# A change to a kernel

A Trainium2 kernel in raw Bass. Each change is traced through the code before it is run; then its result is given, and at the end why.

## The inputs

From the reference program:

~~~python
D_MODEL = 1024
BATCH = 1
SEQ = 256
DEPTH = 1
FOX_HEADS = 8
FOX_HEAD_DIM = 128
FOX_WIDTH = FOX_HEADS * FOX_HEAD_DIM
FOX_BLOCK = 128
GDN_HEADS = 8
GDN_HEAD_K = 128
GDN_HEAD_V = 128
GDN_K_WIDTH = GDN_HEADS * GDN_HEAD_K
GDN_V_WIDTH = GDN_HEADS * GDN_HEAD_V
GDN_CONV = 4
GDN_CONV_CH = 2 * GDN_K_WIDTH + GDN_V_WIDTH
GDN_CHUNK = 64
D_FF = 2816
FFN_CONV = 3
EPS = 1e-6
IN_SIZES = (FOX_WIDTH, FOX_WIDTH, FOX_WIDTH, FOX_HEADS,
            GDN_K_WIDTH, GDN_K_WIDTH, GDN_V_WIDTH, GDN_HEADS, GDN_HEADS, GDN_V_WIDTH,
            D_MODEL, D_MODEL)
D_IN = sum(IN_SIZES)
DEPTH_2 = 4
N_MIXERS = 3
D_FF_2 = 4 * D_MODEL
RMS_EPS = 1e-6
Q_BLOCK = 128
N_BUCKETS = 32
MAX_DISTANCE = 128
N_BIAS_HEADS = 16
A_HEADS = 16
A_HEAD_DIM = 64
IDX_HEADS = 8
IDX_DIM = 64
TOPK_MAX = 256
A_IN = A_HEADS * A_HEAD_DIM + 2 * A_HEAD_DIM + IDX_HEADS * IDX_DIM + IDX_DIM + IDX_HEADS
B_HEADS = 16
B_KV_HEADS = 4
B_HEAD_DIM = 64
WINDOW = 128
C_HEADS = 16
C_Q_RANK = 256
C_KV_RANK = 128
def setup_inputs(seed=0):
    out = dict(first_inputs(seed))
    for name, value in second_inputs(seed + 1).items():
        if name != "x":
            out[name + "_2"] = value
    return out
def setup_inputs(seed=0):
    import zlib
    import numpy as np
    out = dict(_drawn_inputs(seed))
    spreads = {}
    factors = {'a_q_gain_2': 8.0,
     'a_k_gain_2': 8.0,
     'b_q_gain_2': 8.0,
     'b_k_gain_2': 8.0,
     'c_q_a_gain_2': 8.0,
     'c_kv_a_gain_2': 7.903,
     'c_q_gain_2': 8.0,
     'c_k_gain_2': 8.0}
    for name, (base, spread) in spreads.items():
        noise = np.random.default_rng([zlib.crc32(name.encode()), seed]).standard_normal(out[name].shape)
        drawn = base * np.exp(spread * noise) if base else spread * noise
        out[name] = __import__('jax').numpy.asarray(drawn.astype(out[name].dtype))
    for name, factor in factors.items():
        out[name] = (out[name] * factor).astype(out[name].dtype)
    return out
~~~

## The kernel

This version passes the check below. Parts that the changes do not touch are left out, as marked.

~~~python
from contextlib import ExitStack
import numpy as np
import concourse.bass as bass
from concourse import mybir
P = 128
F32 = mybir.dt.float32
F32R = mybir.dt.float32r
I32 = mybir.dt.int32
ALU = mybir.AluOpType
ACT = mybir.ActivationFunctionType
AX = mybir.AxisListType.X
S = 256
NT = S // P
D = 1024
KD = D // P
EPS = 1e-6
RAW, SPL = 8, 4
CHUNK = 1024
COLS = 512
# ... lines 20 to 26 left out
BUCKETS, MAX_DIST = 32, 128
# ... lines 28 to 31 left out
    half = BUCKETS // 2
# ... lines 33 to 44 left out
def build(nc, x, norm_mix, w_in, fox_f_bias, gdn_conv_w, gdn_a_log, gdn_dt_bias, gdn_norm,
# ... lines 46 to 52 left out
    with ctx:
# ... lines 54 to 58 left out
        def sem(name):
            if name not in sems:
                sems[name] = ctx.enter_context(nc.semaphore("s_" + name))
            return sems[name]
# ... lines 63 to 65 left out
        wh = sb("wh", [P, SPL, CHUNK], F32R)
        wl = sb("wl", [P, SPL, CHUNK], F32R)
        X = sb("X", [P, NT, D])
        hTh = sb("hTh", [P, KD, S], F32R)
        hTl = sb("hTl", [P, KD, S], F32R)
        uTh = sb("uTh", [P, 4, S], F32R)
        uTl = sb("uTl", [P, 4, S], F32R)
        hid = sb("hid", [P, NT * COLS])
# ... lines 74 to 86 left out
        mhalf = sb("mhalf", [P, 64])
        lg_t = sb("lg", [P, 6, LGW])
        pts_t = sb("pts", [P, 4, 3 * P])
        def slot(n, width=SLOT, off=0):
            return A[:, n * SLOT + off:n * SLOT + off + width]
        UP = psum("UP", [P, 2 * COLS])
        AC = psum("AC", [P, 4 * COLS])
        TP = psum("TP", [P, 2 * COLS])
        def up(t, w=COLS):
            return UP[:, t * COLS:t * COLS + w]
        def acc(n, w=COLS, off=0):
            return AC[:, n * COLS + off:n * COLS + off + w]
# ... lines 99 to 103 left out
        def small(n):
            small_top[0] += n
            assert small_top[0] <= SMALL
            return sm[:, small_top[0] - n:small_top[0]]
        bias_table = nc.dram_tensor("bias_table", [AH, 3 * P], F32).ap()
        row_src = []
        def gain_rows(view, n, half=False):
            first = sum(r[1] for r in row_src)
# ... lines 112 to 148 left out
        items = []
# ... lines 150 to 158 left out
        def two_blocks(view, c0, k_tiles=KD):
            return [add_block(column_block(view, k_tiles, c0 + j * COLS, COLS)) for j in range(2)]
        def add_ffn(f):
# ... lines 162 to 181 left out
            tail = dn_chunks(n - 1)
# ... lines 183 to 196 left out
        it_ffn = [add_ffn(0)]
        layer_blocks = []
        for layer in range(layers):
# ... lines 200 to 237 left out
        split_done = sem("split_done")
        spl_free = sem("spl_free")
# ... lines 240 to 243 left out
        T_STAGES = []
# ... lines 245 to 249 left out
        O_GDN, G_FOX, G_GDN, Y_SUM = 4, 3, 5, 2
# ... lines 251 to 253 left out
        t_ffn = [add_t(Xv, g_ffn)]
        t_mix = []
        for layer in range(layers):
# ... lines 257 to 260 left out
        for layer in range(layers):
# ... lines 262 to 264 left out
        stage_of = {it: n for n, it in first_item.items()}
        whole = (t_in1,)
        rms_order = [t_in1, t_ffn[0], "final"] + [n for n in normed if n > t_ffn[0]]
        t_ready = sem("t_ready")
        t_done = sem("t_done")
        t_high = sem("t_high")
        t_split = sem("t_split")
        ss_done = sem("ss_done")
# ... lines 273 to 282 stand in the diff
        conv_step = sem("conv_step")
        gate_done = sem("gate_done")
        prod_done = sem("prod_done")
        fm_blocks = blk_gqkv + blk_fqk
# ... lines 287 to 295 left out
        def a_core():
            def half(h):
# ... lines 298 to 304 left out
        def b_core():
            def half(h):
# ... lines 307 to 336 left out
        LT = (slice(0, P), slice(P + 1, 3 * P + 1))
# ... lines 338 to 394 left out
        def small_loads(sp):
# ... lines 396 to 401 left out
            for dst, src in ((rc_bias[:, 0:8], fox_f_bias[0]), (rc_bias[:, 8:16], gdn_dt_bias[0]),
                             (rc_alog, gdn_a_log[0]), (rc_gdn, gdn_norm[0]), (rc_cq, c_q_gain_2[0]),
                             (rc_ck, c_k_gain_2[0]), (rc_sink, b_sinks_2[0])):
                sp.dma_start(dst, src.partition_broadcast(P)).then_inc(sem("rowc_in"), 16)
            sp.dma_start(posi[:, :], positions_2[0].rearrange("(t p) -> p t", p=P), allow_slow_non_contiguous=True)\
              .then_inc(sem("rowc_in"), 16)
        def ready(engine, n, half=1):
            if n == t_in1:
                engine.wait_ge(sem("x_in"), 16)
            elif n == t_gdn:
                engine.wait_ge(t_ready, 1)
            elif n == t_y:
                engine.wait_ge(t_ready, 2 + half)
            elif n in t_mix:
                engine.wait_ge(t_ready, 4 + 2 * t_mix.index(n) + half)
# ... lines 417 to 422 left out
        def item_chunks(it):
            kind, c0 = items[it][0:2]
            return range(c0, c0 + (len(items[it][2]) if kind == "block" else 4))
        def accumulated(engine, it):
            kind, c0 = items[it][0:2]
            engine.wait_ge(spl_free, c0 + (len(items[it][2]) if kind == "block" else 8 * items[it][3]))
        def rms_index(n):
            return rms_order.index(n)
        def delta_rule_act(act, A_, link, read_gate):
# ... lines 432 to 434 left out
            A_(ge[:, :, 16:24], gx[:, :, 16:24], ACT.Exp, scale=-1.0).then_inc(sem("g_exp"), 1)
# ... lines 436 to 927 left out
        def latent_pe(pe, M, transposes, b, block_mm):
# ... lines 929 to 939 left out
            for n in range(16):
# ... lines 941 to 944 left out
                dst = AC if n % 2 == 0 else TP
# ... lines 946 to 950 left out
        def _(sp):
            sp.dma_start(Xv, x[0].rearrange("(t p) d -> p t d", p=P)).then_inc(sem("x_in"), 16)
            def load(c, j=None, it=0):
                if c >= RAW:
                    sp.wait_ge(split_done, c - RAW + 1 + (8 * it if j is not None else 0))
                for off, w, src in chunks[c].pieces:
                    dst = raw_view(c)[:, :, off:off + w]
                    sp.dma_start(dst, src).then_inc(raw_in(c), 16)
            def ffn_load(c, f, up_, k, it):
# ... lines 960 to 965 left out
                elif f == 0:
                    kk, b = divmod(k, 2)
                    wd = w_down[0].rearrange("(i k p) n -> p i k n", p=P, k=2)
                    sp.dma_start(raw_view(c), wd[:, bass.ds(it, 1), kk, b * COLS:(b + 1) * COLS]).then_inc(raw_in(c), 16)
# ... lines 970 to 972 left out
                else:
                    kk, b = divmod(k, 2)
# ... lines 975 to 977 left out
            first = True
            for item in items:
                if item[0] == "block":
                    for c in range(item[1], item[1] + len(item[2])):
                        load(c)
                    if first:
                        first = False
                        small_loads(sp)
                        at = 0
                        for view, n, half in row_src[1:]:
                            for h in range(2 if half else 1):
                                dst = stage1[at:at + n, 64 * h:64 * h + 64] if half else stage1[at:at + n, :]
                                sp.dma_start(dst, view).then_inc(sem("rows_in"), 16)
                            at += n
                else:
                    _, c0, f, n = item
# ... lines 994 to 1003 left out
            for cb in range(2):
                upto(sp, "t_ready", 4 + 2 * layers + cb)
                cols = slice(cb * COLS, (cb + 1) * COLS)
                sp.dma_start(rows_out[:, :, cols], X[:, :, cols]).then_inc(sem("out_done"), 16)
            sp.wait_ge(sem("out_done"), 32)
        @block.scalar
        def _(act):
            A_ = act.activation
            chain = [0]
            def link(ins):
                chain[0] += 1
                ins.then_inc(sem("act_chain"), 1)
                act.wait_ge(sem("act_chain"), chain[0])
            def high(c, it=None):
                if it is None:
                    act.wait_ge(raw_in(c), arrive[c])
                    if c >= SPL:
                        act.wait_ge(spl_free, c - SPL + 1)
                else:
                    act.wait_ge(raw_in(c), it * per_iteration(arrive, c) + arrive[c])
                    act.wait_ge(spl_free, it * 8 + (c - SPL + 1))
                A_(wh[:, c % SPL, 0:size(c)], raw[:, c % RAW, 0:size(c)], ACT.Copy).then_inc(high_done, 1)
# ... lines 1026 to 1039 left out
            def read_block(it, dst, w, scale=None, func=ACT.Copy, square=None):
# ... lines 1041 to 1045 left out
                if square:
                    for t in range(NT):
                        to, src = square(t)
# ... lines 1049 to 1054 left out
            def sum_squares(n):
                if T_STAGES[n][1] is None:
                    return
                ready(act, n)
                square_rows(rms_index(n))
            def square_rows(q):
# ... lines 1061 to 1064 left out
                last.then_inc(ss_done, 1)
            def scaled(n):
                if T_STAGES[n][1] is not None:
                    act.wait_ge(r_done, rms_index(n) + 1)
            def high_half(n, half):
                gain = T_STAGES[n][1]
                act.wait_ge(t_done, 2 * n + half + 1)
                for quarter in range(2):
                    k0 = 4 * half + 2 * quarter
                    if gain is None:
                        last = A_(hTh[:, k0:k0 + 2, :], tpb(quarter).rearrange("p (k s) -> p k s", s=S), ACT.Copy)
                    else:
                        for k in range(2):
                            last = A_(hTh[:, k0 + k, :], tpb(quarter, S, k * S), ACT.Copy,
                                      scale=gains[:, gain + k0 + k:gain + k0 + k + 1])
                    last.then_inc(t_high, 1)
            def fox_core():
                for i in range(H1 // 2 + 3):
                    if i < H1 // 2:
                        for h in (2 * i, 2 * i + 1):
                            act.wait_ge(m_done, h + 1)
                            for t in range(NT):
                                cols = lg_t[:, h % 6, LT[t]]
# ... lines 1088 to 1091 left out
                    if 2 <= i < H1 // 2 + 2:
                        for h in (2 * i - 4, 2 * i - 3):
# ... lines 1094 to 1096 left out
                            A_(pts_t[:, h % 4, :], tpb(h % 2, 3 * P), ACT.Copy).then_inc(pe_done, 1)
                    if i >= 3:
                        for h in (2 * i - 6, 2 * i - 5):
                            act.wait_ge(pv_done, h + 1)
                            A_(hTh[:, h, :], acc(h % 2, S), ACT.Copy).then_inc(fh_done, 1)
            def att_core(n):
                hb, pb = AH * n, PAIRS * n
                seg = LTS if att_list[n].get("sink") else LT
                for i in range(PAIRS + 3):
                    if i < PAIRS:
                        for h in (2 * i, 2 * i + 1):
                            act.wait_ge(max_done, hb + h + 1)
                            for t in range(NT):
                                cols = lg_t[:, h % 6, seg[t]]
# ... lines 1111 to 1114 left out
                    if 2 <= i < PAIRS + 2:
                        if i >= 4:
                            act.wait_ge(ov_done, pb + i - 3)
                        for h in (2 * i - 4, 2 * i - 3):
                            act.wait_ge(tr_done, hb + h + 1)
                            A_(pts_t[:, h % 4, :], tpb(h % 2, 3 * P), ACT.Copy).then_inc(ev_done, 1)
                    if i >= 3:
                        act.wait_ge(ov_done, pb + i - 2)
                        A_(hTh[:, i - 3, :], acc((i - 3) % 2, S), ACT.Copy).then_inc(oh_done, 1)
# ... lines 1124 to 1134 stand in the diff
                        high(c0 + 4)
                        high_half(stage_of[it], 1)
                        sum_squares(stage_of[it])
                        high(c0 + 5)
                        high(c0 + 6)
                        scaled(stage_of[it])
                        act.wait_ge(spl_free, c0 + 4)
                        hidden_rows(lambda t: acc(2 + t))
                        high(c0 + 7)
                    else:
                        act.wait_ge(spl_free, used)
                        hidden_rows(up)
                        if nxt:
# ... lines 1148 to 1162 stand in the diff
                        else:
                            high(dn + k)
                body(0, None, True)
# ... lines 1166 to 1171 stand in the diff
            high_half(t_in1, 0)
            def feature_block(m):
                if m >= 2:
                    act.wait_ge(ft_done, m - 1)
                read_block(fm_blocks[m], lambda t: tk(m)[:, t, :], COLS, r_tok)
            def silu(m):
                act.wait_ge(fm_done, m + 1)
                part = slot(m // 2, 1024, (m % 2) * 1024)
                A_(part, part, ACT.Silu).then_inc(silu_done, 1)
# ... lines 1181 to 1211 left out
            act.wait_ge(t_ready, 5)
            square_rows(2)
            for layer in range(layers):
# ... lines 1215 to 1217 left out
                else:
# ... lines 1219 to 1226 left out
                    if kind == 0:
                        for h in range(8):
# ... lines 1229 to 1231 left out
                            A_(LG[:, h % 2, :], up(h % 2, 3 * P), ACT.Relu, scale=0.125)\
                                .then_inc(sem("ir_done"), 1)
                    gq = g_aq + lb if kind == 0 else g_bq
                    for half in range(2):
                        upto(act, "qt_done", 2 * SI[layer] + half + 1)
                        src = TP[:, :] if half == 0 else AC[:, 2 * COLS:4 * COLS]
                        A_(slot(4, 1024, 1024 * half), src, ACT.Copy, scale=gains[:, gq:gq + 1])\
                            .then_inc(sem("qc_done"), 1)
# ... lines 1240 to 1246 stand in the diff
            chain = [0]
            def link(ins):
                chain[0] += 1
                ins.then_inc(sem("pool_chain"), 1)
                pool.wait_ge(sem("pool_chain"), chain[0])
# ... lines 1252 to 1279 left out
                link(pool.memset(view, 1.0))
                select(view, -w, [[-2 * w, n], [0, w]], 1, 0.0)
                select(view, 2 * w - 1, [[2 * w, n], [0, w]], -1, 0.0)
            pool.nop().then_inc(sem("const_done"), 1)
            def rms(q):
# ... lines 1285 to 1290 stand in the diff
                link(pool.tensor_tensor(ss, ss, mhalf[:, 0:NT], ALU.pow))
                pool.tensor_tensor(r_tok, r_tok, ss, ALU.mult).then_inc(r_done, 1)
            rms(0)
            pool.wait_ge(sem("rel_built"), 1)
            pool.dma_start(bias_table, stage_bt).then_inc(sem("bias_out"), 16)
            upto(pool, "nr_in", 1)
            pool.tensor_tensor(nr, nr, mhalf[:, 0:32], ALU.pow).then_inc(sem("nr_done"), 1)
# ... lines 1298 to 1324 left out
            pool.tensor_tensor(oss, oss, mhalf[:, 0:16], ALU.pow).then_inc(sem("ro_done"), 1)
            pool.wait_ge(t_ready, 1)
# ... lines 1327 to 1337 left out
            pool.wait_ge(t_split, 4 * t_y + 4)
            pool.wait_ge(sem("bias_out"), 16)
            load_bias(0)
            pool.dma_start(slot(2, D), norm_final.partition_broadcast(P)).then_inc(sem("nf_in"), 16)
# ... lines 1342 to 1344 left out
            for layer in range(layers):
# ... lines 1346 to 1350 left out
                if kind == 2:
# ... lines 1352 to 1354 left out
                    pool.tensor_tensor(lat_ss, lat_ss, mhalf[:, 0:4], ALU.pow).then_inc(sem("lr_done"), 1)
                    for n in range(2):
                        upto(pool, "h3_in", n + 1)
                        pool.tensor_tensor(hss[:, 32 * n:32 * n + 32], hss[:, 32 * n:32 * n + 32], mhalf[:, 0:32],
                                           ALU.pow).then_inc(sem("h3_done"), 1)
                else:
# ... lines 1361 to 1372 left out
                    for h in range(AH):
# ... lines 1374 to 1379 left out
                                pool.tensor_copy(lg_t[:, h % 6, c:c + 1], nsink[:, h:h + 1])
                        pool.tensor_tensor(BM[:, h % 2, 0:P], BIAS[:, h, P:S], mask[:, 0:P], ALU.add)
                        pool.tensor_tensor(BM[:, h % 2, P:3 * P], BIAS[:, h, :], mask[:, P:3 * P], ALU.add)\
                            .then_inc(bm_done, 1)
# ... lines 1384 to 1394 stand in the diff
            chain = [0]
            def link(ins):
                chain[0] += 1
                ins.then_inc(sem("dve_chain"), 1)
                dve.wait_ge(sem("dve_chain"), chain[0])
            def rest(c, it=None):
                dve.wait_ge(high_done, c + 1 if it is None else it * 8 + (c + 1))
                n = size(c)
                V.tensor_tensor(wl[:, c % SPL, 0:n], raw[:, c % RAW, 0:n], wh[:, c % SPL, 0:n].bitcast(F32),
                                ALU.subtract).then_inc(split_done, 1)
            def ahead(it, between=None):
                if it < len(items):
                    cs_ = list(item_chunks(it))
                    for i, c in enumerate(cs_):
                        rest(c)
# ... lines 1410 to 1416 stand in the diff
                            between()
                        if i == 0 and it - 1 in stage_of and items[it - 1][0] == "block":
                            low_half(stage_of[it - 1], 1)
                            if it - 1 == after_final:
                                final_norm()
            def final_norm():
                dve.wait_ge(r_done, 3)
                upto(dve, "nf_in", 16)
                for half in range(2):
                    cols = slice(half * COLS, (half + 1) * COLS)
# ... lines 1427 to 1430 left out
            def low_half(n, half):
                gain = T_STAGES[n][1]
                for quarter in range(2):
                    k0 = 4 * half + 2 * quarter
                    dve.wait_ge(t_high, 4 * n + 2 * half + quarter + 1)
                    if gain is None:
                        last = V.tensor_tensor(hTl[:, k0:k0 + 2, :], tpb(quarter).rearrange("p (k s) -> p k s", s=S),
                                               hTh[:, k0:k0 + 2, :].bitcast(F32), ALU.subtract)
                    else:
                        for k in range(2):
                            last = V.scalar_tensor_tensor(hTl[:, k0 + k, :], tpb(quarter, S, k * S),
                                                          gains[:, gain + k0 + k:gain + k0 + k + 1],
                                                          hTh[:, k0 + k, :].bitcast(F32), ALU.mult, ALU.subtract)
                    last.then_inc(t_split, 1)
            def fox_core():
                for i in range(H1 // 2 + 3):
# ... lines 1447 to 1467 left out
                    if i >= 3:
                        for h in (2 * i - 6, 2 * i - 5):
                            dve.wait_ge(fh_done, h + 1)
                            V.tensor_tensor(hTl[:, h, :], acc(h % 2, S), hTh[:, h, :].bitcast(F32),
                                            ALU.subtract).then_inc(o_done, 1)
            def att_core(n):
# ... lines 1474 to 1476 left out
                for i in range(PAIRS + 3):
# ... lines 1478 to 1502 left out
                    if i >= 3:
                        dve.wait_ge(oh_done, pb + i - 2)
                        V.tensor_tensor(hTl[:, i - 3, :], acc((i - 3) % 2, S), hTh[:, i - 3, :].bitcast(F32),
                                        ALU.subtract).then_inc(ol_done, 1)
            def ffn(f, it):
                n, b = it_n[f], it_base[f]
                c0 = items[it][1]
                cv = slot(0, 1024).rearrange("p (k s) -> p k s", s=S)
                fc = fconvw[:, :, :]
                def conv(j, static):
                    def w(tap, k):
                        tile = (k // 2) * 22 + k % 2
                        if static is None:
                            return fc[:, tap, bass.ds(j * 2 + tile, 1)]
                        return fc[:, tap, 2 * static + tile:2 * static + tile + 1]
                    dve.wait_ge(ut_done, j + (b + 1))
                    for tap in (2, 1, 0):
                        d = 2 - tap
                        for k in range(4):
                            src = TP[:, k * S:(k + 1) * S - d]
                            if tap == 2:
                                last = V.tensor_scalar(cv[:, k, :], src, w(tap, k), None, ALU.mult)
                            else:
                                last = V.scalar_tensor_tensor(cv[:, k, d:S], src, w(tap, k), cv[:, k, d:S],
                                                              ALU.mult, ALU.add)
                        last.then_inc(conv_step, 1)
                        dve.wait_ge(conv_step, j * 3 + (3 * b + 3 - tap))
                def body(j, nxt, begin=False):
                    if nxt:
                        for k in range(4):
# ... lines 1533 to 1550 stand in the diff
                        else:
                            rest(c0 + 8 * (n - 1) + 4 + k)
                body(0, True, True)
# ... lines 1554 to 1563 stand in the diff
                    g = gid(it)
                    accumulated(dve, it)
                    for t in range(NT):
                        v = X[:, t, j * COLS:(j + 1) * COLS]
                        last = V.tensor_tensor(v, v, bank(g, t), ALU.add)
                    last.then_inc(blk_free(g), 1)
                for j, it in enumerate(blocks):
                    ahead(it + 1, lambda: add(j, it))
            upto(dve, "gt_done", 1)
            V.tensor_copy(gains[:, 0:KD], up(0, KD)).then_inc(sem("gains_done"), 1)
# ... lines 1574 to 1576 left out
            def conv4(m):
                dve.wait_ge(ft_done, m + 1)
                dst = slot(m // 2, 1024, (m % 2) * 1024).rearrange("p (k s) -> p k s", s=S)
                for tap in (3, 2, 1, 0):
                    d = 3 - tap
                    for k in range(4):
                        w = convw[:, tap * 24 + 4 * m + k:tap * 24 + 4 * m + k + 1]
                        src = TP[:, k * S:(k + 1) * S - d]
# ... lines 1585 to 1645 left out
            last.then_inc(t_ready, 1)
# ... lines 1647 to 1656 left out
            for n, (blocks, gate, gated) in enumerate(((blk_bf, G_FOX, blk_gf), (blk_bg, G_GDN, blk_gg))):
                for j, it in enumerate(blocks):
# ... lines 1659 to 1662 left out
                    for t in range(NT):
                        cols = slice(j * COLS, (j + 1) * COLS)
                        dst = tok(Y_SUM)[:, t, cols] if n == 0 else tok(gate)[:, t, cols]
                        last = V.tensor_tensor(dst, tok(gate)[:, t, cols], bank(g, t), ALU.mult)
                    last.then_inc(blk_free(g), 1)
                    if n == 1:
                        evacuated(dve, it)
                        V.tensor_tensor(tok(Y_SUM)[:, :, cols], tok(Y_SUM)[:, :, cols], tok(gate)[:, :, cols],
                                        ALU.add).then_inc(t_ready, 1)
            upto(dve, "x_again", 16)
            residual_blocks(blk_wo)
# ... lines 1674 to 1680 stand in the diff
                if kind == 2:
                    latent_dve(dve, V, link, b, ahead)
                else:
# ... lines 1684 to 1693 stand in the diff
        @block.tensor
        def _(pe):
            M = pe.matmul
            second_half = [None]
            att_wait = [None]
            def use(c, it, outs, lh, ll, k0, first, last):
                pe.wait_ge(split_done, c + 1 if it is None else it * 8 + (c + 1 - 8))
                ch = chunks[c]
                w_hi = wh[:, c % SPL, 0:size(c)].rearrange("p (k n) -> p k n", k=ch.nk)
                w_lo = wl[:, c % SPL, 0:size(c)].rearrange("p (k n) -> p k n", k=ch.nk)
                for k in range(ch.nk):
                    if second_half[0] is not None and lh is hTh and (k0 + k) % 2 == 0:
                        pe.wait_ge(t_split, second_half[0] + (k0 + k) // 2 + 1)
                        if k0 + k == KD - 2:
                            second_half[0] = None
                    if att_wait[0] is not None:
                        pe.wait_ge(att_wait[0][0], att_wait[0][1] + k0 + k + 1)
                        if k0 + k == KD - 1:
                            att_wait[0] = None
                    for t in range(NT):
                        a_hi = lh[:, k0 + k, t * P:(t + 1) * P]
                        a_lo = ll[:, k0 + k, t * P:(t + 1) * P]
# ... lines 1716 to 1721 stand in the diff
                if n is not None:
                    if n in whole:
                        stage_half(n, 0)
                        if n == t_in1:
                            upto(pe, "mix_in", 16)
                            transposes([(up(0, KD), stage0[0:KD, :])], sem("gt_done"))
                            upto(pe, "gains_done", 1)
                    hidden(n)
                _, c0, cs_, g = items[it]
                if g >= 2:
                    pe.wait_ge(blk_free(g), g // 2)
                k0 = k_first
# ... lines 1734 to 1741 left out
            def transposes(pairs, signal):
# ... lines 1743 to 1745 left out
                last.then_inc(signal, 1)
            def stage_half(n, half):
                src = T_STAGES[n][0]
                ready(pe, n, half)
                if half == 1:
                    pe.wait_ge(t_split, 4 * n + 2)
                transposes([(TP[:, k * S + t * P:k * S + (t + 1) * P],
                             src[:, t, (4 * half + k) * P:(4 * half + k + 1) * P])
                            for k in range(4) for t in range(NT)], t_done)
            def hidden(n):
                second_half[0] = 4 * n
            def fox_core():
                for i in range(H1 // 2 + 3):
                    if i < H1 // 2:
                        for h in (2 * i, 2 * i + 1):
                            if h >= 2:
                                pe.wait_ge(m_done, h - 1)
                            dst = acc(2 + h % 2, 3 * P)
# ... lines 1764 to 1789 left out
            def att_core(n):
                c = att_list[n]
                hb, pb = AH * n, PAIRS * n
                for i in range(PAIRS + 3):
# ... lines 1794 to 1807 left out
                    if i >= 3:
# ... lines 1809 to 1812 left out
                        dst = lambda h: AC[64 * (h % 2):64 * (h % 2) + 64, (p % 2) * COLS:(p % 2) * COLS + S]
# ... lines 1814 to 1819 left out
            def ffn(f, it):
                n, b = it_n[f], it_base[f]
                c0 = items[it][1]
                ups = [up(t) for t in range(NT)]
                def up_mm(c, j, outs=ups, mid=None, at=None):
                    for k in range(4):
                        use(c + k, j, outs, hTh, hTl, 2 * k, k == 0, k == 3)
                        if k == at:
                            mid()
# ... lines 1829 to 1845 stand in the diff
                hidden(stage_of[it])
                up_mm(c0, None, [acc(2 + t) for t in range(NT)], lambda: stage_half(stage_of[it], 1), 0)
                up_mm(c0 + 4, None, ups, lambda: transpose_hidden(0), 1)
                pe.wait_ge(ul_done, b + 1)
                dn_mm(c0 + 8, None, True, False)
                transpose_hidden(1)
                with pe.Fori(2, n) as j:
                    up_mm(c0 + 4, j)
                    pe.wait_ge(ul_done, j + b)
                    dn_mm(c0 + 8, j, False, False)
# ... lines 1856 to 1861 stand in the diff
                if m >= 1:
                    pe.wait_ge(fm_done, m)
                transposes([(TP[:, k * S + t * P:k * S + (t + 1) * P], tk(m)[:, t, k * P:(k + 1) * P])
                            for k in range(4) for t in range(NT)], ft_done)
            for m in range(6):
# ... lines 1867 to 1872 left out
                if m == 2:
                    upto(pe, "rows_in", 16 * sum(2 if half else 1 for _, _, half in row_src[1:]))
                    evacuated(pe, fm_blocks[1])
                    transposes([(acc(0, n_gain_rows - KD), stage1[0:n_gain_rows - KD, :])], sem("gt_done"))
# ... lines 1877 to 1903 left out
            for layer in range(layers):
                b, kind = layer_blocks[layer], layer % 3
                if kind == 2:
                    latent_pe(pe, M, transposes, b, block_mm)
                else:
                    short_pe(pe, M, transposes, b, block_mm, layer)
                att_core(layer)
                if gid(b["out"][0]) % 2:
# ... lines 1912 to 1918 stand in the diff
        "a_w_in_2", "a_q_gain_2", "a_k_gain_2", "a_w_out_2",
        "b_w_in_2", "b_q_gain_2", "b_k_gain_2", "b_sinks_2", "b_w_out_2",
        "c_w_in_2", "c_q_a_gain_2", "c_w_q_b_2", "c_kv_a_gain_2", "c_w_kv_b_2", "c_q_gain_2", "c_k_gain_2",
        "c_w_out_2"]
# ... lines 1923 to 1935 left out
~~~

## The check

Each version is built for the chip and then run in the instruction-level simulator with its race detector on. The run must end, and the outputs must be finite and agree with the reference within bounds. A version can fail by a data race, a semaphore race, a deadlock, NaN or inf, wrong values, a read of memory that it has not written, or a refusal by the build. The simulator fills memory that was never written with NaN and refuses most reads of bytes that still belong to an earlier tile.

## Change 1, to the kernel above

~~~diff
--- before.py
+++ after.py
@@ -273,10 +273,12 @@
         r_done = sem("r_done")
         ss = small(2)
         r_tok = small(2)
+        r_sq = small(2)
         it_n = [items[i][3] for i in it_ffn]
         it_base = [sum(it_n[:f]) for f in range(layers + 1)]
+        u_base = [2 * b - it_n[0] if b else 0 for b in it_base]
         hid_done = sem("hid_done")
-        sq_done = sem("sq_done")
+        relu_done = sem("relu_done")
         ut_done = sem("ut_done")
         uh_done = sem("uh_done")
         ul_done = sem("ul_done")
@@ -1124,11 +1126,9 @@
             def ffn(f, it):
                 n, b = it_n[f], it_base[f]
                 c0 = items[it][1]
-                squared = f > 0
                 def hidden_rows(src):
                     for t in range(NT):
-                        last = A_(hid[:, t * COLS:(t + 1) * COLS], src(t), ACT.Relu if squared else ACT.Copy,
-                                  scale=r_tok[:, t:t + 1])
+                        last = A_(hid[:, t * COLS:(t + 1) * COLS], src(t), ACT.Copy, scale=r_tok[:, t:t + 1])
                     last.then_inc(hid_done, 1)
                 def body(j, used, nxt):
                     if used is None:
@@ -1148,15 +1148,11 @@
                             for k in range(4):
                                 high(c0 + 4 + k, j)
                     dn = c0 + 8 if nxt else c0 + 8 * (n - 1) + 4
-                    if squared:
-                        act.wait_ge(ut_done, j + (b + 1))
-                        A_(uTh[:, :, :], TP[:, :].rearrange("p (k s) -> p k s", s=S), ACT.Copy).then_inc(uh_done, 1)
-                    else:
-                        act.wait_ge(conv_step, j * 3 + 3 * (b + 1))
-                        A_(slot(0, 512), slot(0, 512), ACT.Silu).then_inc(gate_done, 1)
-                        act.wait_ge(prod_done, j + (b + 1))
-                        A_(uTh[:, 0:2, :], slot(1, 512).rearrange("p (k s) -> p k s", s=S), ACT.Copy)\
-                            .then_inc(uh_done, 1)
+                    act.wait_ge(conv_step, j * 3 + 3 * (b + 1))
+                    A_(slot(0, 512), slot(0, 512), ACT.Silu).then_inc(gate_done, 1)
+                    act.wait_ge(prod_done, j + (b + 1))
+                    A_(uTh[:, 0:2, :], slot(1, 512).rearrange("p (k s) -> p k s", s=S), ACT.Copy)\
+                        .then_inc(uh_done, 1)
                     for k in range(4):
                         if nxt:
                             high(dn + k, j)
@@ -1166,6 +1162,51 @@
                 with act.Fori(1, n - 1) as j:
                     body(j, j * 8 + c0, True)
                 body(n - 1, c0 + 8 * (n - 1), False)
+            def ffn_squared(f, it):
+                n, b = it_n[f], it_base[f]
+                c0 = items[it][1]
+                def u_high(j, half):
+                    act.wait_ge(hid_done, j + (b + 1))
+                    A_(uTh[:, 2 * half:2 * half + 2, :],
+                       hid[:, half * COLS:(half + 1) * COLS].rearrange("p (k s) -> p k s", s=S), ACT.Copy)\
+                        .then_inc(uh_done, 1)
+                def relu(src):
+                    A_(hid[:, :], src, ACT.Relu).then_inc(relu_done, 1)
+                high(c0 + 4)
+                high_half(stage_of[it], 1)
+                sum_squares(stage_of[it])
+                high(c0 + 5)
+                high(c0 + 6)
+                act.wait_ge(ss_done, rms_index(stage_of[it]) + 1)
+                act.wait_ge(spl_free, c0 + 4)
+                relu(AC[:, 2 * COLS:4 * COLS])
+                high(c0 + 7)
+                u_high(0, 0)
+                u_high(0, 1)
+                for k in range(4):
+                    high(c0 + 8 + k)
+                with act.Fori(1, n - 1) as j:
+                    act.wait_ge(ul_done, j * 2 + u_base[f])
+                    act.wait_ge(spl_free, j * 8 + c0)
+                    relu(UP[:, :])
+                    for half in range(2):
+                        high(c0 + 4 + 2 * half, j)
+                        high(c0 + 5 + 2 * half, j)
+                        u_high(j, half)
+                    for k in range(4):
+                        high(c0 + 8 + k, j)
+                tail = c0 + 8 * (n - 1) + 4
+                act.wait_ge(ul_done, 2 * (n - 1) + u_base[f])
+                act.wait_ge(spl_free, tail - 4)
+                relu(UP[:, :])
+                high(tail)
+                high(tail + 1)
+                act.wait_ge(spl_free, tail - 2)
+                u_high(n - 1, 0)
+                high(tail + 2)
+                act.wait_ge(spl_free, tail)
+                u_high(n - 1, 1)
+                high(tail + 3)
             act.dma_start(stage0[0:KD, :], row_src[0][0]).then_inc(sem("mix_in"), 16)
             ahead(0)
             upto(act, "gains_done", 1)
@@ -1240,7 +1281,7 @@
                 att_core(layer)
                 for it in b["out"]:
                     ahead(it + 1)
-                ffn(layer + 1, it_ffn[layer + 1])
+                ffn_squared(layer + 1, it_ffn[layer + 1])
                 ahead(it_ffn[layer + 1] + 1)
         @block.gpsimd
         def _(pool):
@@ -1285,6 +1326,11 @@
                 pool.wait_ge(ss_done, q + 1)
                 link(pool.tensor_scalar(r_tok, ss, 1.0 / D, EPS, ALU.mult, ALU.add))
                 pool.tensor_tensor(r_tok, r_tok, mhalf[:, 0:NT], ALU.pow).then_inc(r_done, 1)
+            def rms_squared(q):
+                pool.wait_ge(ss_done, q + 1)
+                link(pool.tensor_scalar(r_sq, ss, 1.0 / D, EPS, ALU.mult, ALU.add))
+                link(pool.tensor_tensor(r_sq, r_sq, mhalf[:, 0:NT], ALU.pow))
+                pool.tensor_tensor(r_sq, r_sq, r_sq, ALU.mult).then_inc(r_done, 1)
             def rms_after_final(q):
                 pool.wait_ge(ss_done, q + 1)
                 link(pool.tensor_scalar(ss, ss, 1.0 / D, EPS, ALU.mult, ALU.add))
@@ -1384,11 +1430,7 @@
                 if layer == 2:
                     pool.wait_ge(ov_done, 3 * PAIRS)
                     load_bias(1)
-                rms(rms_index(t_ffn[layer + 1]))
-                b0, n = it_base[layer + 1], it_n[layer + 1]
-                with pool.Fori(0, n) as j:
-                    pool.wait_ge(hid_done, j + (b0 + 1))
-                    pool.tensor_tensor(hid[:, :], hid[:, :], hid[:, :], ALU.mult).then_inc(sq_done, 1)
+                rms_squared(rms_index(t_ffn[layer + 1]))
         @block.vector
         def _(dve):
             V = dve
@@ -1410,7 +1452,7 @@
                         if i == 0 and it in stage_of and stage_of[it] in t_mix:
                             f = items[it - 1]
                             dve.wait_ge(spl_free, f[1] + 8 * f[3] - 2)
-                            add_to_x(t_ready, 0)
+                            add_to_x(t_ready, 0, f[2])
                         if i == min(1, len(cs_) - 1) and it in stage_of and stage_of[it] not in whole:
                             low_half(stage_of[it], 0)
                         if i == len(cs_) - 2 and between is not None:
@@ -1533,18 +1575,13 @@
                             rest(c0 + 4 + k, j)
                             if begin and k == 0:
                                 low_half(stage_of[it], 1)
-                    if f > 0:
-                        dve.wait_ge(uh_done, j + (b + 1))
-                        V.tensor_tensor(uTl[:, :, :], TP[:, :].rearrange("p (k s) -> p k s", s=S),
-                                        uTh[:, :, :].bitcast(F32), ALU.subtract).then_inc(ul_done, 1)
-                    else:
-                        conv(j, None if nxt else n - 1)
-                        dve.wait_ge(gate_done, j + (b + 1))
-                        V.tensor_tensor(slot(1, 512), slot(0, 512), slot(0, 512, 512), ALU.mult).then_inc(prod_done, 1)
-                        dve.wait_ge(prod_done, j + (b + 1))
-                        dve.wait_ge(uh_done, j + (b + 1))
-                        V.tensor_tensor(uTl[:, 0:2, :], slot(1, 512).rearrange("p (k s) -> p k s", s=S),
-                                        uTh[:, 0:2, :].bitcast(F32), ALU.subtract).then_inc(ul_done, 1)
+                    conv(j, None if nxt else n - 1)
+                    dve.wait_ge(gate_done, j + (b + 1))
+                    V.tensor_tensor(slot(1, 512), slot(0, 512), slot(0, 512, 512), ALU.mult).then_inc(prod_done, 1)
+                    dve.wait_ge(prod_done, j + (b + 1))
+                    dve.wait_ge(uh_done, j + (b + 1))
+                    V.tensor_tensor(uTl[:, 0:2, :], slot(1, 512).rearrange("p (k s) -> p k s", s=S),
+                                    uTh[:, 0:2, :].bitcast(F32), ALU.subtract).then_inc(ul_done, 1)
                     for k in range(4):
                         if nxt:
                             rest(c0 + 8 + k, j)
@@ -1554,10 +1591,52 @@
                 with dve.Fori(1, n - 1) as j:
                     body(j, True)
                 body(n - 1, False)
-            def add_to_x(signal, cb):
+            def ffn_squared(f, it):
+                n, b, ub = it_n[f], it_base[f], u_base[f]
+                c0 = items[it][1]
+                def relu_squared(j, src):
+                    dve.wait_ge(relu_done, j + (b - it_n[0] + 1))
+                    V.tensor_tensor(hid[:, :], src, hid[:, :], ALU.mult).then_inc(hid_done, 1)
+                def u_low(j, half):
+                    dve.wait_ge(uh_done, j * 2 + (ub + half + 1))
+                    V.tensor_tensor(uTl[:, 2 * half:2 * half + 2, :],
+                                    hid[:, half * COLS:(half + 1) * COLS].rearrange("p (k s) -> p k s", s=S),
+                                    uTh[:, 2 * half:2 * half + 2, :].bitcast(F32), ALU.subtract).then_inc(ul_done, 1)
+                rest(c0 + 4)
+                low_half(stage_of[it], 1)
+                rest(c0 + 5)
+                rest(c0 + 6)
+                relu_squared(0, AC[:, 2 * COLS:4 * COLS])
+                rest(c0 + 7)
+                u_low(0, 0)
+                u_low(0, 1)
+                for k in range(4):
+                    rest(c0 + 8 + k)
+                with dve.Fori(1, n - 1) as j:
+                    relu_squared(j, UP[:, :])
+                    for half in range(2):
+                        rest(c0 + 4 + 2 * half, j)
+                        rest(c0 + 5 + 2 * half, j)
+                        u_low(j, half)
+                    for k in range(4):
+                        rest(c0 + 8 + k, j)
+                tail = c0 + 8 * (n - 1) + 4
+                relu_squared(n - 1, UP[:, :])
+                rest(tail)
+                rest(tail + 1)
+                u_low(n - 1, 0)
+                rest(tail + 2)
+                u_low(n - 1, 1)
+                rest(tail + 3)
+            def add_to_x(signal, cb, f):
+                if f > 0:
+                    dve.wait_ge(r_done, rms_index(t_ffn[f]) + 1)
                 for t in range(NT):
-                    last = V.tensor_tensor(X[:, t, cb * COLS:(cb + 1) * COLS],
-                                           X[:, t, cb * COLS:(cb + 1) * COLS], acc(2 * t + cb), ALU.add)
+                    v = X[:, t, cb * COLS:(cb + 1) * COLS]
+                    if f > 0:
+                        last = V.scalar_tensor_tensor(v, acc(2 * t + cb), r_sq[:, t:t + 1], v, ALU.mult, ALU.add)
+                    else:
+                        last = V.tensor_tensor(v, v, acc(2 * t + cb), ALU.add)
                 last.then_inc(signal, 1)
             def residual_blocks(blocks, last_signal=None):
                 def add(j, it):
@@ -1674,7 +1753,7 @@
             ffn(0, it_ffn[0])
             def second_columns(f):
                 accumulated(dve, it_ffn[f])
-                add_to_x(t_ready, 1)
+                add_to_x(t_ready, 1, f)
             ahead(it_ffn[0] + 1, lambda: second_columns(0))
             for layer in range(layers):
                 b, kind = layer_blocks[layer], layer % 3
@@ -1684,10 +1763,10 @@
                     short_dve(dve, V, link, b, ahead, layer)
                 att_core(layer)
                 residual_blocks(b["out"])
-                ffn(layer + 1, it_ffn[layer + 1])
+                ffn_squared(layer + 1, it_ffn[layer + 1])
                 if layer == layers - 1:
                     dve.wait_ge(spl_free, items[it_ffn[layer + 1]][1] + 8 * it_n[layer + 1] - 2)
-                    add_to_x(t_ready, 0)
+                    add_to_x(t_ready, 0, layer + 1)
                     second_columns(layer + 1)
                 else:
                     ahead(it_ffn[layer + 1] + 1, lambda: second_columns(layer + 1))
@@ -1716,6 +1795,22 @@
                         M(outs[t], a_hi, w_hi[:, k, :], start=first and k == 0, stop=False)
                         M(outs[t], a_hi, w_lo[:, k, :], start=False, stop=False)
                         ins = M(outs[t], a_lo, w_hi[:, k, :], start=False, stop=last and k == ch.nk - 1)
+                ins.then_inc(spl_free, 1)
+            def use_across(c, it, outs, k0):
+                pe.wait_ge(split_done, c + 1 if it is None else it * 8 + (c + 1 - 8))
+                w_hi = wh[:, c % SPL, :].rearrange("p (k n) -> p k n", n=COLS)
+                w_lo = wl[:, c % SPL, :].rearrange("p (k n) -> p k n", n=COLS)
+                if second_half[0] is not None:
+                    pe.wait_ge(t_split, second_half[0] + k0 // 2 + 1)
+                    if k0 == KD - 2:
+                        second_half[0] = None
+                for k in range(2):
+                    a_hi, a_lo = hTh[:, k0 + k, :], hTl[:, k0 + k, :]
+                    for m, out_ in enumerate(outs):
+                        cols = slice(m * P, (m + 1) * P)
+                        M(out_, w_hi[:, k, cols], a_hi, start=k0 + k == 0 and m % 2 == 0, stop=False)
+                        M(out_, w_hi[:, k, cols], a_lo, start=False, stop=False)
+                        ins = M(out_, w_lo[:, k, cols], a_hi, start=False, stop=k0 + k == KD - 1 and m % 2 == 1)
                 ins.then_inc(spl_free, 1)
             def block_mm(it, lh=hTh, ll=hTl, k_first=0, tail=None):
                 n = stage_of.get(it)
@@ -1829,17 +1924,13 @@
                 def dn_mm(c, j, first, last, nxt=None):
                     for k in range(4):
                         kk, cb = (k % 2, k // 2) if last else (k // 2, k % 2)
-                        use(c + k, j, [acc(2 * t + cb) for t in range(NT)], uTh, uTl,
-                            (2 if f > 0 else 1) * kk, first and kk == 0, last and kk == 1)
+                        use(c + k, j, [acc(2 * t + cb) for t in range(NT)], uTh, uTl, kk,
+                            first and kk == 0, last and kk == 1)
                         if k == 2 and nxt is not None:
                             stage_half(nxt, 0)
                 def transpose_hidden(j):
-                    if f > 0:
-                        pe.wait_ge(sq_done, j + (b - it_base[1] + 1))
-                        cols = lambda t, k: hid[:, t * COLS + k * P:t * COLS + (k + 1) * P]
-                    else:
-                        pe.wait_ge(hid_done, j + (b + 1))
-                        cols = lambda t, k: hid[:, t * COLS + k * P:t * COLS + (k + 1) * P]
+                    pe.wait_ge(hid_done, j + (b + 1))
+                    cols = lambda t, k: hid[:, t * COLS + k * P:t * COLS + (k + 1) * P]
                     transposes([(TP[:, k * S + t * P:k * S + (t + 1) * P], cols(t, k))
                                 for k in range(4) for t in range(NT)], ut_done)
                 nxt = stage_of.get(it + 1)
@@ -1856,6 +1947,32 @@
                     transpose_hidden(j)
                 pe.wait_ge(ul_done, b + n)
                 dn_mm(c0 + 4 + 8 * (n - 1), None, False, True, None if nxt in whole else nxt)
+            def ffn_squared(f, it):
+                n, b, ub = it_n[f], it_base[f], u_base[f]
+                c0 = items[it][1]
+                def up_mm(c, j, dst, mid=None):
+                    for k in range(4):
+                        use_across(c + k, j, [dst[:, m * S:(m + 1) * S] for m in range(4)], 2 * k)
+                        if k == 0 and mid is not None:
+                            stage_half(mid, 1)
+                def dn_mm(c, j, i, first, last, nxt=None):
+                    for k in range(4):
+                        kk, cb = (k % 2, k // 2) if last else (k // 2, k % 2)
+                        if k in (0, 1 if last else 2):
+                            pe.wait_ge(ul_done, i + (kk + 1))
+                        use(c + k, j, [acc(2 * t + cb) for t in range(NT)], uTh, uTl, 2 * kk,
+                            first and kk == 0, last and kk == 1)
+                        if k == 2 and nxt is not None:
+                            stage_half(nxt, 0)
+                hidden(stage_of[it])
+                up_mm(c0, None, AC[:, 2 * COLS:4 * COLS], stage_of[it])
+                up_mm(c0 + 4, None, UP)
+                dn_mm(c0 + 8, None, ub, True, False)
+                with pe.Fori(2, n) as j:
+                    pe.wait_ge(hid_done, j + b)
+                    up_mm(c0 + 4, j, UP)
+                    dn_mm(c0 + 8, j, j * 2 + (ub - 2), False, False)
+                dn_mm(c0 + 4 + 8 * (n - 1), None, ub + 2 * (n - 1), False, True, stage_of.get(it + 1))
             upto(pe, "ident_done", 1)
             def feature_transpose(m):
                 evacuated(pe, fm_blocks[m])
@@ -1912,7 +2029,7 @@
                     pe.wait_ge(ol_done, PAIRS * (layer + 1))
                 for it in b["out"]:
                     block_mm(it, tail=stage_of.get(it + 1))
-                ffn(layer + 1, it_ffn[layer + 1])
+                ffn_squared(layer + 1, it_ffn[layer + 1])
 _INS = ["x", "norm_mix", "w_in", "fox_f_bias", "gdn_conv_w", "gdn_a_log", "gdn_dt_bias", "gdn_norm",
         "w_branch_fox", "w_branch_gdn", "w_out", "norm_ffn", "w_up", "ffn_conv_w", "w_down", "norm_final",
         "positions_2", "rel_bias_2", "norm_mix_2", "norm_mlp_2", "w_up_2", "w_down_2",
~~~

### Trace

1. Hunks in order.
- Names: `r_sq = small(2)`, `u_base`, and `relu_done` in place of `sq_done`.
- ACT `ffn`: its squared arms go. New `ffn_squared` touches hid, uTh, AC banks 2-3 and UP.
- Pool: `rms_squared` writes r_sq. The squaring loop over hid goes.
- DVE: `ffn` loses its f > 0 arm. `ffn_squared` is new. `add_to_x` takes f and scales by r_sq.
- PE: `use_across` swaps the operands. `ffn_squared` drops the transposes of hid through TP.
- Call sites on ACT, DVE and PE change to match.

2. Algebra. The old value was relu(r·u)²; the new one is relu(u)², with r² applied in `add_to_x`. As r > 0, the two are equal. `rms_squared` forms ss/D+EPS, raises it to -1/2, then multiplies it by itself, with `link` between dependent steps. The down projection is linear per token, so `scalar_tensor_tensor(v, acc, r_sq, v, mult, add)` is right: one PSUM tensor, one [P,1] scalar, one SBUF tensor.

3. `use_across`. Stationary `w_hi[:, k, cols]` is [128,128] and moving `hTh[:, k0+k, :]` is [128,256], giving feature tile m over 256 tokens. Four outputs of 1 KiB fill two banks, with m = 0,1 in the first. Do two groups in one bank clear each other? `start=k0 + k == 0 and m % 2 == 0` fires only on the first matmul issued into each bank. Tile m = 1 then finds its bits clear and overwrites. That is the first of the idioms the Trainium skill's PSUM page permits, with disjoint columns. Stop falls on the last matmul of the odd tile, the last in the bank. The terms hi·hi, hi·lo and lo·hi are all present. The layout m·S+s matches `"p (k s) -> p k s"` into uTh, and tile k was feature tile k before.

4. Counts. Before f, ul_done and uh_done hold n0 + 2(b - n0) = 2b - n0, which is `u_base`. At f=1 b = n0, so ub = n0. hid_done gains one per trip in both forms, so b is its base. relu_done starts at b - n0. hid_done passes from ACT increments to DVE increments, but all of ffn 0's finish before its PE waits and the later t_ready, so the wait for b+1 can only be met by the new one.

5. Chunk numbering: up0 c0..+3, up1 +4..7, dn0 +8..11, up2 +12..15, dn1 +16..19. ACT and DVE handle +4 to +11 statically. At j=1 they take +12..15 (`c0+4..7, j`) then +16..19. The last loop trip, n-2, ends at c0+8(n-1)+3, and tail is the next chunk. Both engines interleave `high` and `rest` in the same order. PE at j=2 waits split_done 16+c0+4+1-8 = c0+13, which is up2.

6. Are the PSUM banks read before being overwritten? The first relu waits spl_free c0+4, so up0 is complete. PE then writes UP, and dn0 touches AC only after ul_done ≥ ub+1, which follows uh_done, hid_done and both reads of AC. For UP, relu(1) waits c0+8 (up1 finished), DVE waits relu_done, and PE's up2 waits hid_done ≥ b+2, the increment of relu_squared(1). At j = n-1 it waits b+n-1, from relu_squared(n-2). The tail relu waits tail-4 = c0+8(n-1), the end of up(n-1). While UP is read PE is writing AC, so the banks differ.

7. hid. relu(j) waits `ul_done, j * 2 + u_base[f]`, i.e. both u_low of j-1. Each of those waited for its u_high, so every reader is finished. DVE squares in place after relu_done. u_high waits hid_done j+b+1. The new `wait_ge(ss_done, ...)` also orders any scratch write of `square_rows`, whose body is left out.

8. uTh/uTl against PE. In a middle trip dn uses kk = k//2. u_high(1,0) follows `high(c0+5, 1)`, which waited spl_free c0+10: dn0 chunks +8 and +9, the readers of half 0, are done. u_high(1,1) follows a wait for c0+12. The tail waits tail-2, then tail, explicitly. u_low follows through uh_done. PE asks ul_done ub+2(j-1)+kk+1 in the loop. In the last dn, kk = k%2 and the waits sit at k = 0 and 1. All match.

9. Can it stall? At trip 0, ACT's high +4..6 need c0+1..3, relu needs c0+4, and u_high(0,0) needs DVE's relu_squared(0), which sits after rest(c0+6). high(+8..11) needs up1, whose chunks are all split before. At j=1, high(+12) needs dn0's first chunk; that needs ul_done ub+1 and rest(+8), both already issued. high(+16) needs up2's first chunk, which needs hid_done b+2 and rest(+12), both earlier. At the tail, u_high(n-1,0) needs two chunks of dn(n-2), whose splits and up(n-1) are earlier. There is no cycle.

10. Waits removed. ACT no longer waits r_done in the MLPs. Could its next `square_rows` overwrite ss while Pool reads it? The next sum follows `ready`, a t_ready wait; those increments come from `add_to_x`, which waits `r_done, rms_index(t_ffn[f]) + 1`. Closed by that line. r_sq is next rewritten after a later ss_done, which follows both adds. Pool now leaves the MLP early; its next layer's opening lines are left out, so what they write meanwhile is not visible.

11. PE hand-offs. stage_half(mid,1) after k=0 waits t_split 4n+2. k0=6 waits 4n+4, so TP has been read before the next stage_half(nxt,0). That one waits t_ready, which needs spl_free c0+8n-2, i.e. both cb=0 chunks; DVE reads acc 0 and 2 while PE writes acc 1 and 3. `f[2]` is the ffn index in the item tuple.

12. Space and operands. r_sq adds two columns against `assert small_top[0] <= SMALL`; SMALL is not printed. relu over UP or AC spans two banks, as `A_` over `TP[:, :]` elsewhere does. DVE takes one PSUM input, and Pool touches only SBUF.

13. No fault follows from the printed lines. The riskiest access is the rewrite of uTh half 0 while the previous down product runs, closed by `high(c0 + 5 + 2 * half, j)` and `act.wait_ge(spl_free, tail - 2)`. The unseen parts are SMALL, Pool's next-layer start and the body of `square_rows`. The forecast is a pass.

Verdict before the run: it passes the check (chance of passing: 85 in 100).

### Result

The version passed the check. It also gave the right result on a Trainium2 chip.

## Why change 1 passed

A near version failed with a data race:

~~~text
RaceCondition: Single-core race (core 0)
WRITE(t_hid) without proper synchronization with prior op READ(t_hid) which is DVE instruction #963, but this WRITE is only synchronized with DVE instructions through #962.
Prior Instruction I-5003 : DVE TensorTensor wait:S[s_uh_done]>=12 out=[dt.float32r@t_uTl_set:[[1024, 128], [1, 512]]] in=[dt.float32@t_hid_set:[[1024, 128], [1, 512]], dt.float32@t_uTh_set:[[1024, 128], [1, 512]]] op=AluOpType.subtract  update:S[s_ul_done]++1
[cut]
~~~

From that version to this one:

~~~diff
--- before.py
+++ after.py
@@ -1187,4 +1187,5 @@
                     high(c0 + 8 + k)
                 with act.Fori(1, n - 1) as j:
+                    act.wait_ge(ul_done, j * 2 + u_base[f])
                     act.wait_ge(spl_free, j * 8 + c0)
                     relu(UP[:, :])
@@ -1196,4 +1197,5 @@
                         high(c0 + 8 + k, j)
                 tail = c0 + 8 * (n - 1) + 4
+                act.wait_ge(ul_done, 2 * (n - 1) + u_base[f])
                 act.wait_ge(spl_free, tail - 4)
                 relu(UP[:, :])
~~~

`hid` is the tight spot. In `ffn_squared` ACT's `relu` for trip j overwrites it, while DVE's two `u_low` of trip j-1 read it last. Its other wait, `act.wait_ge(spl_free, j * 8 + c0)`, shows that PE finished the up product of trip j. PE issues that product before the down product that waits on `ul_done`, and the last `rest` that product needs stands before `u_low(j-1, 1)` on DVE, so it does not cover both `u_low` of trip j-1. The line that orders the write is `act.wait_ge(ul_done, j * 2 + u_base[f])`; the tail has the same wait with n - 1.

The near version lacked both. With `D_FF` 2816 and 256 features a trip, ffn 0 has 11 trips, so at f = 1 `u_base` is 11. The message's `s_uh_done>=12` is then `u_low(0, 0)`, DVE #963. The unnamed write is likely `relu(UP[:, :])` at j = 1. Its `spl_free` value c0 + 8 needs `rest(c0 + 7)`, which stands just before `u_low(0, 0)` and so is likely #962, exactly where the message says synchronization ends.

The rule comes from the message: a write must be synchronized with the earlier read on another engine. The skill overview agrees that engines meet only through semaphores.

The trace in hindsight. The forecast was right. Step 7 decided it: it quotes the `ul_done` wait and shows that 2j increments above `u_base` cover both `u_low` of trip j-1. Step 13 names the rewrite of uTh as the riskiest access; the near run points to `hid`, which step 7 had already closed. The doubts of steps 7, 10 and 12 rested on left-out lines (Pool's next-layer start, the body of `square_rows`, SMALL). The pass settles them for the checker, and the right result on the chip agrees.

To carry over. When a buffer is rewritten each trip by one engine and last read by another, check that the writer waits on a semaphore raised by that last read, or by a later compute instruction or drain of the reading engine; a count from a third engine does not cover it by itself, but does where that engine had, itself or through a chain of waits, waited for the read, or for such a later instruction, before raising the count.
